# A change to a kernel

A Trainium2 kernel in raw Bass. Each change is traced through the code before it is run; then its result is given, and at the end why.

## The inputs

From the reference program:

~~~python
D_MODEL = 1024
BATCH = 1
SEQ = 512
DEPTH = 1
MEM_LEN = 256
POOL_WINDOWS = (2, 4, 8, 16)
POOL_GROUPS = 4
POOL_GROUP_DIM = D_MODEL // 8
POOL_DIM = POOL_GROUPS * POOL_GROUP_DIM
MLA_HEADS = 8
QK_NOPE_DIM = 128
QK_ROPE_DIM = 64
V_HEAD_DIM = 128
Q_LORA_RANK = 384
KV_LORA_RANK = 256
MLA_V_DIM = MLA_HEADS * V_HEAD_DIM
ROPE_THETA = 10000.0
Q_BLOCK = 128
XATTN_HEADS = 4
XATTN_HEAD_DIM = 128
XATTN_DIM = XATTN_HEADS * XATTN_HEAD_DIM
N_BRANCHES = 3
IN_SPLIT_SIZES = (POOL_DIM, Q_LORA_RANK, KV_LORA_RANK, QK_ROPE_DIM, XATTN_DIM, N_BRANCHES * D_MODEL)
D_IN = sum(IN_SPLIT_SIZES)
N_GROUPS = 4
EXPERTS_PER_GROUP = 8
N_EXPERTS = N_GROUPS * EXPERTS_PER_GROUP
TOP_K = 2
D_EXPERT = D_MODEL // 4
MOE_BLOCK = 128
RMS_EPS = 1e-6
NEG_INF = -1e30
DEPTH_2 = 2
HEAD_DIM = 64
A_Q_HEADS = 8
A_KV_HEADS = 2
WINDOW = 128
B_HEADS = 8
WIN_ROWS = 8
WIN_COLS = 16
QCOLS = 16
KCOLS = QCOLS + WIN_COLS
C_Q_HEADS = 8
C_KV_HEADS = 2
A_Q = A_Q_HEADS * HEAD_DIM
BRANCH_WIDTH = A_Q
def setup_inputs(seed=0):
    out = dict(first_inputs(seed))
    for name, value in second_inputs(seed + 1).items():
        if name != "x":
            out[name + "_2"] = value
    return out
def setup_inputs(seed=0):
    import zlib
    import numpy as np
    out = dict(_drawn_inputs(seed))
    spreads = {}
    factors = {'gate_b': 3.481,
     'q_norm_g': 3.494,
     'mem_norm_g': 3.924,
     'b_router_group': 5.914,
     'b_router_expert': 4.364,
     'ffn1_norm_2': 4.73,
     'mix_norm_2': 8.0,
     'sink_a_2': 8.0,
     'rpb_b_2': 6.037,
     'qnorm_c_2': 8.0,
     'knorm_c_2': 8.0,
     'ffn2_norm_2': 4.974,
     'final_norm_2': 2.728}
    for name, (base, spread) in spreads.items():
        noise = np.random.default_rng([zlib.crc32(name.encode()), seed]).standard_normal(out[name].shape)
        drawn = base * np.exp(spread * noise) if base else spread * noise
        out[name] = __import__('jax').numpy.asarray(drawn.astype(out[name].dtype))
    for name, factor in factors.items():
        out[name] = (out[name] * factor).astype(out[name].dtype)
    return out
~~~

## The kernel

This version passes the check below. Parts that the changes do not touch are left out, as marked.

~~~python
import math
from contextlib import ExitStack, contextmanager
import numpy as np
import concourse.bass as bass
from concourse import mybir
F32 = mybir.dt.float32
F32R = mybir.dt.float32r
I32 = mybir.dt.int32
ALU = mybir.AluOpType
ACT = mybir.ActivationFunctionType
AX = mybir.AxisListType
P = 128
# ... lines 13 to 80 left out
    def next(self, name, k=1):
        self.n[name] = self.n.get(name, 0) + k
        return self.now(name)
# ... lines 84 to 96 left out
        before = dict(self.n)
# ... lines 98 to 142 left out
        self.opens, self.closes, self.to, self.sink = opens, closes, to, sink
class Product:
    def __init__(self, bank, opens, acts, low, after):
        self.bank, self.opens, self.acts, self.low, self.after = bank, opens, acts, low, after
# ... lines 147 to 156 left out
        self.table, self.sink, self.opens, self.closes, self.to, self.late = table, sink, opens, closes, to, late
# ... lines 158 to 171 left out
def build(nc, mem, x, meta, positions, tables, g1, g2, tab, w8, w6, wp, wexp, y, rows_in, rows_out):
# ... lines 173 to 175 left out
    def sem(name):
        return ctx.enter_context(nc.semaphore(name))
    with ctx:
# ... lines 179 to 188 left out
        e_hid_hi = nc.alloc_sbuf_tensor_at("e_hid_hi", [P, PARTS * W_COLS], F32, offset=at)
        at = nc.sbuf_base
        fast_lo = sb("fast_lo", [P, QUAD, 7 * HALF], F32R)
        hid_lo = nc.alloc_sbuf_tensor_at("hid_lo", [P, HID, L], F32R, offset=at)
        e_hid_lo = nc.alloc_sbuf_tensor_at("e_hid_lo", [P, HID * L], F32, offset=at)
        merged = sb("merged", [P, DC, L])
        raw = sb("raw", [P, 2, PANEL * P])
        at = nc.sbuf_base
        w_hi = sb("w_hi", [P, 2, PANEL * P], F32R)
        e_w_hi = nc.alloc_sbuf_tensor_at("e_w_hi", [P, W_COLS], F32, offset=at)
        at = nc.sbuf_base
        w_lo = sb("w_lo", [P, 2, PANEL * P], F32R)
        e_w_lo = nc.alloc_sbuf_tensor_at("e_w_lo", [P, W_COLS], F32, offset=at)
        qb = sb("qb", [P, 4, L])
        kv = sb("kv", [P, 2 * L + 2 * 5 * P])
        kb = kv[:, 0:2 * L].rearrange("p (a c) -> p a c", a=2)
        vb = kv[:, 2 * L:].rearrange("p (a b c) -> p a b c", a=2, b=5)
        s_all = sb("s_all", [P, 4 * BANK])
        s_sb = s_all[:, 0:3 * 5 * P].rearrange("p (a c) -> p a c", c=5 * P)
        slots = s_all[:, 0:(AHEAD + 1) * BANK].rearrange("p (a c) -> p a c", c=BANK)
        at = nc.sbuf_base
        p_all = sb("p_all", [P, 2 * 2 * 3 * P])
        front_hi = nc.alloc_sbuf_tensor_at("front_hi", [P, 3 * BLOCK], F32R, offset=at)
        at_step = nc.alloc_sbuf_tensor_at("at_step", [P, 8, 2 * STEPS], F32R, offset=at + 4 * 1024)
        pT = p_all[:, 0:2 * 5 * P].rearrange("p (a b c) -> p a b c", a=2, b=5)
        t32 = sb("t32", [P, 3, L])
        cs = sb("cs", [P, 2, L])
        at = nc.sbuf_base
        aux = sb("aux", [P, 2, 864])
        front_lo = nc.alloc_sbuf_tensor_at("front_lo", [P, 3 * BLOCK], F32R, offset=at)
        at_column = nc.alloc_sbuf_tensor_at("at_column", [P, 8, P], F32R, offset=at)
        fourth_hi = sb("fourth_hi", [P, BLOCK], F32R)
        fourth_lo = sb("fourth_lo", [P, BLOCK], F32R)
        masks = sb("masks", [P, COLUMNS["band"][1]])
        const = sb("const", [P, RESIDENT])
        p1 = sb("p1", [P, N_G1])
        p2 = sb("p2", [P, N_G2])
        weigh = sb("weigh", [P, 2 * 2 + 2 * 2 + 3 * 2])
        sinks = sb("sinks", [P, 8 + 2 + 2])
        stat = sb("stat", [P, 2, AHEAD + 1])
        share = sb("share", [P, 2 * 4])
        q_root = sb("q_root", [P, 2 * 17])
        nought = sb("nought", [P, 1])
        ps = ctx.enter_context(nc.psum_tensor("ps", [P, 2 * N_ACC, BANK], F32))
        def table(name):
            return const[:, COLUMNS[name][0]:COLUMNS[name][0] + COLUMNS[name][1]]
        ident, ones, pairs = table("ident"), table("ones"), table("pairs")
        route_at = COLUMNS["rising"][0]
        n_route = COLUMNS["before"][0] + P - route_at
        def route_table(name):
            at = COLUMNS[name][0] - route_at
            return masks[:, at:at + COLUMNS[name][1]]
        kr = aux[:, 0, 0:SEQ]
        x_root, mem_root = aux[:, 1, 0:SEQ], aux[:, 0, 0:MEM]
        x_squares, mem_squares = e_hid_lo[:, 4 * L:4 * L + DC * SEQ], e_hid_hi[:, 4 * L:4 * L + DC * MEM]
        mem_raw = qb[:, :, :].rearrange("p a c -> p (a c)")
        hid4_hi = hid_hi[:, 0:4, :].rearrange("p a c -> p (a c)")
        hid4_lo = hid_lo[:, 0:4, :].rearrange("p a c -> p (a c)")
        aux_flat = flat(aux[:, :, :])
        vb_flat = kv[:, 2 * L:]
        keys_tail = vb_flat[:, 0:GRID_W]
        near = vb_flat[0:64, 5 * P:6 * P + META]
        qm = aux_flat[:, META_QUERIES:META_QUERIES + 4 * META]
        const_in = sem("const_in")
        x_in = [sem(f"x_in{i}") for i in range(2)]
        mem_in = sem("mem_in")
        rest_in = sem("rest_in")
        layer_in = sem("layer_in")
        table_in = sem("table_in")
        tab_in = [sem(f"tab_in{i}") for i in range(2)]
        raw_in = [sem(f"raw_in{i}") for i in range(2)]
        hi_done = sem("hi_done")
        lo_done = sem("lo_done")
        acc_full = [sem(f"acc_full{i}") for i in range(N_ACC)]
        acc_free = [sem(f"acc_free{i}") for i in range(N_ACC)]
        src_ready = sem("src_ready")
        squares = sem("squares")
        sums_ready = sem("sums_ready")
        normed_chunk = sem("normed_chunk")
        normed_hi = sem("normed_hi")
        h_ready = sem("h_ready")
        q_ready = sem("q_ready")
        raw_q = sem("raw_q")
        swapped = sem("swapped")
        max_ready = sem("max_ready")
        exp_done = sem("exp_done")
        probs_ready = sem("probs_ready")
        out_hi_done = sem("out_hi_done")
        p_scores = sem("p_scores")
        p_max = sem("p_max")
        p_exp = sem("p_exp")
        p_turned = sem("p_turned")
        p_copied = [sem(f"p_copied{i}") for i in range(2)]
        p_inverse = sem("p_inverse")
        p_spread = sem("p_spread")
        parts_ready = sem("parts_ready")
        gate_ready = sem("gate_ready")
        gate_used = sem("gate_used")
        merged_ready = sem("merged_ready")
        silu_ready = sem("silu_ready")
        hid_ready = sem("hid_ready")
        trig_ready = sem("trig_ready")
        ident_ready = sem("ident_ready")
        weighed = sem("weighed")
        joint_ready = sem("joint_ready")
        pair_in = [sem(f"pair_in{i}") for i in range(2)]
        pair_hi = sem("pair_hi")
        four_hi = sem("four_hi")
        pair_lo_pool = sem("pair_lo_pool")
        pair_lo_dve = sem("pair_lo_dve")
        s_one = sem("s_one")
        s_two = sem("s_two")
        s_three = sem("s_three")
        s_four = sem("s_four")
        product_done = sem("product_done")
        x_added = sem("x_added")
        v_ready = sem("v_ready")
        v_hi = sem("v_hi")
        x_squared = sem("x_squared")
        x_hi = sem("x_hi")
        root_inverse = sem("root_inverse")
        route_in = sem("route_in")
        moe_go = sem("moe_go")
        counts_ready = sem("counts_ready")
        rows_ready = sem("rows_ready")
        h_rows_ready = sem("h_rows_ready")
        rows_sent = sem("rows_sent")
        e_in = [[sem(f"e_in{i}_{j}") for j in range(2 * PARTS)] for i in range(2)]
        o_in = [sem(f"o_in{i}") for i in range(2)]
        o_used = sem("o_used")
        o_silu = sem("o_silu")
        o_done = sem("o_done")
        o_turned = sem("o_turned")
        o_ready = sem("o_ready")
        x_row_in = [sem(f"x_row_in{i}") for i in range(2)]
        x_turned = sem("x_turned")
        x_ready = sem("x_ready")
        up_used = sem("up_used")
        silu_done = sem("silu_done")
        a_done = sem("a_done")
        a_turned = sem("a_turned")
        a_ready = sem("a_ready")
        down_used = sem("down_used")
        y_row = sem("y_row")
        y_row_out = [sem(f"y_row_out{i}") for i in range(2)]
        picked_in = [sem(f"picked_in{i}") for i in range(4)]
        summed = sem("summed")
        y_ready = sem("y_ready")
        y_out = sem("y_out")
        def acc(b, n):
            return ps[:, 2 * b:2 * b + 2, 0:HALF] if n == L else ps[:, 2 * b, 0:n]
        def as_acc(ap, n):
            return ap.rearrange("p (a c) -> p a c", a=2) if n == L else ap
        def acc_flat(b):
            return ps[:, 2 * b:2 * b + 2, :].rearrange("p a c -> p (a c)")
        def rows_of_head(h):
            return slice(64 * h, 64 * h + 64)
        def keys_between(lo, hi):
            return lambda h: kv[rows_of_head(h), L + lo:L + hi]
        def grouped_pairs(kind, meta=True):
            windowed = kind == "a"
            everything = [(keys_between(META, META + 2 * P), 0), (keys_between(META + 2 * P, L + META), 2 * P)]
            pairs = []
            for j in range(4):
                for i in range(4):
                    j0, j1 = (max(0, i - 1), min(4, i + 2)) if windowed else (0, 4)
                    n, at = P * (j1 - j0), [544, 0, 16, 416][i]
# ... lines 356 to 426 left out
        swapped_at = e_hid_lo[:, 0:3 * L].rearrange("p (a c) -> p a c", c=L)
# ... lines 428 to 456 left out
        def out_chunk(kind, base, s):
            where = {"mla": base * 2 + s.to, "mem": base * 2 + (MEM_O + s.to)}[kind]
# ... lines 459 to 519 left out
        def _(pe):
# ... lines 521 to 1040 left out
            def mixer(n, at):
# ... lines 1042 to 1044 left out
                for kind in "abc":
                    if kind == "b":
# ... lines 1047 to 1061 left out
                    else:
# ... lines 1063 to 1080 left out
                        linear(L, h_all(L), ready if kind == "a" else None)
                        if kind == "a":
                            norm_sum(L)
                        linear(n, h_all(n, at))
                        if kind == "a":
# ... lines 1086 to 1088 left out
                        for j in range(4):
                            if j == 3:
                                linear(L, h_all(L))
                            elif kind == "c" or j:
                                linear(n, h_all(n, at))
                            if kind == "c":
# ... lines 1095 to 1097 left out
                        paired_attention(grouped_pairs(kind, meta), GROUPED_A if kind == "a" else GROUPED_C,
# ... lines 1099 to 1112 left out
        def _(act):
            T = Tally()
            def split(m, count, width=PANEL):
                slot = m % 2
                act.wait_ge(raw_in[slot], 16 * count + 16)
                act.activation(w_hi[:, slot, 0:width * P], raw[:, slot, 0:width * P], ACT.Copy).then_inc(hi_done, 1)
# ... lines 1119 to 1129 left out
            def norm(n, n_squares=0, src=None, of=D, to_h=False, to=None):
# ... lines 1131 to 1136 left out
                if to_h:
                    for c in range(DC):
                        act.wait_ge(normed_chunk, T.next("normed"))
                        act.activation(h_hi[:, c, 0:n], t32[:, 2 * (c % 2), 0:n], ACT.Copy).then_inc(normed_hi, 1)
            def attention(steps, kind, base=0):
# ... lines 1142 to 1154 left out
                def turned(t):
# ... lines 1156 to 1160 left out
                    act.activation(pT[:, t % 2, 0:n, 0:s.M], out, ACT.Copy).then_inc(acc_free[ACC_T], 1)
                def high_out(s):
                    b, k = full(ACC_O)
                    T.next("o_hi")
                    act.activation(hid_hi[out_chunk(kind, base, s)], ps[:, 2 * ACC_O + s.to:2 * ACC_O + s.to + 1, :],
                                   ACT.Copy).then_inc(out_hi_done, 1)
# ... lines 1167 to 1174 left out
            def paired_attention(pairs, shape):
# ... lines 1176 to 1182 left out
                def keep(t):
# ... lines 1184 to 1188 left out
                    act.activation(out, src, ACT.Copy).then_inc(p_copied[1], 1)
                def keep_inverse(t):
                    if pairs[t].to == "meta":
                        full(ACC_T)
                        n, src = pairs[t].M, ps[:, 2 * ACC_T + 1, 3 * P:3 * P + pairs[t].M]
                        act.activation(meta_spread(n), src, ACT.Copy).then_inc(p_spread, 1)
                    else:
                        full(ACC_O)
                        act.activation(spread[:, 0:BANK], ps[:, 2 * ACC_O + 1, :], ACT.Copy).then_inc(p_spread, 1)
# ... lines 1198 to 1242 left out
            for c in range(DC):
# ... lines 1244 to 1247 left out
                act.activation(h_hi[:, c, 0:SEQ], t32[:, 2 * (c % 2), 0:SEQ], ACT.Copy).then_inc(normed_hi, 1)
# ... lines 1249 to 1254 left out
            for c in range(DC):
                act.wait_ge(normed_chunk, T.next("normed"))
                act.activation(hid4_hi[:, MEM * c:MEM * (c + 1)], t32[:, 2 * (c % 2), 0:MEM], ACT.Copy).then_inc(normed_hi, 1)
# ... lines 1258 to 1293 left out
            for d in range(DC):
# ... lines 1295 to 1300 left out
                act.activation(h_hi[:, d, 0:SEQ], t32[:, 2 * (d % 2), 0:SEQ], ACT.Copy).then_inc(normed_hi, 1)
            b, k = full()
            T.next("panel")
            act.activation(logits_turned, ps[0:N_GROUPS + EXPERTS, 2 * b, :], ACT.Copy).then_inc(acc_free[b], 1)
# ... lines 1305 to 1308 left out
            for t in range(4):
# ... lines 1310 to 1315 left out
                act.activation(h_rows[t], acc_flat(t), ACT.Copy, scale=token_root[:, t:t + 1]).then_inc(acc_free[t], 1)
                act.drain().then_inc(h_rows_ready, 1)
            T.acc()
            T.acc()
            def keep_rows(s):
# ... lines 1321 to 1323 left out
                act.activation(y_rows[s % 2], acc_flat(2), ACT.Copy).then_inc(y_row, 1)
# ... lines 1325 to 1344 left out
            for t in range(4):
                first = picked[0][t]
                act.wait_ge(picked_in[t], 32)
                act.activation(first, first, ACT.Copy, scale=share[:, t:t + 1]).then_inc(weighed, 1)
            for one in range(2):
                split(PANELS_1 + one, PANELS_1 // 2)
            def high_part(d, n=L):
                act.wait_ge(normed_chunk, T.next("normed"))
                act.activation(h_hi[:, d, 0:n], t32[:, 2 * (d % 2), 0:n], ACT.Copy).then_inc(normed_hi, 1)
# ... lines 1354 to 1356 left out
            def pair_high(p, i):
# ... lines 1358 to 1369 left out
                act.activation(hi_at(i), src, ACT.Copy).then_inc(four_hi if i == S4 else pair_hi, 1)
# ... lines 1371 to 1382 left out
            def finished_chunk(d, gain, n, b=None, then=PANEL, closing=False):
# ... lines 1384 to 1391 left out
                if not closing:
                    act.activation(h_hi[:, d, 0:n], x, ACT.Copy, scale=gain[0][:, gain[1] + d:gain[1] + d + 1]).then_inc(x_hi, 1)
# ... lines 1394 to 1396 left out
            def ffn(layer, n=L, closing=False, second=False):
                def last_high(u, n):
                    act.wait_ge(v_ready, T.next("v"))
                    act.activation(hid_hi[:, u, 0:n], t32[:, u % 2, 0:n], ACT.Copy).then_inc(v_hi, 1)
                def fast_high(k, m, at, count):
                    act.wait_ge(v_ready, T.next("v"))
                    act.activation(fast_hi[:, k, at * m:(at + count) * m], flat(v_halves(m)[:, at:at + count, :]),
                                   ACT.Copy).then_inc(v_hi, 1)
# ... lines 1405 to 1407 left out
                    for u in range(units):
                        closes = u == units - 1
                        j = u % 2
                        b, k = full(3 if u == 1 and g == 0 else 0)
                        if u == 0 and g == 0:
                            sum_root(n, 2)
                            if not second:
                                act.dma_start(p2[:, :], g2[layer, :, :]).then_inc(layer_in, 16)
                        T.next("panel")
                        if fast and closes:
                            pair_high(0, S2)
                            pair_high(0, A12)
                        else:
                            split(T.n["panel"] + 1, T.half("panel", 1), LAST_UNITS if closes else PANEL)
                        act.wait_ge(acc_free[b], k + 1)
                        act.activation(s_sb[:, j, 0:n], s_sb[:, j, 0:n], ACT.Silu).then_inc(silu_ready, 1)
                        if fast and closes:
                            full(1)
                            T.next("panel")
                        else:
                            last_of_panel(1, LAST_UNITS if closes else PANEL)
                        if fast:
                            m = n // 2
                            if u % 2 == 0:
                                fast_high(u // 2, m, 0, 2)
                            else:
                                fast_high(u // 2, m, 2, 2)
                                fast_high(u // 2, m, 4, 3)
                            if u == units - 3:
                                pair_high(0, A11)
                                pair_high(0, S1)
                            if u == units - 2:
                                pair_high(0, S3)
                                pair_high(0, S4)
                            if closes:
                                pair_high(0, A22)
                                fast_pairs()
                        else:
                            last_high(u, n)
                gain = (p2, G2["next"] if second else G2["mix"])
                if not second:
                    act.wait_ge(layer_in, 16 * (layer + 1))
                for d in range(DC):
                    if d == DC - 2:
                        T.turn = 0
                    finished_chunk(d, gain, n, 2 + d % 2 if d < DC - 2 else None, LAST_UNITS if d < DC - 2 else PANEL, closing)
            def mixer(layer, n, at):
                meta = n == L
                for kind in "abc":
                    if kind != "b":
                        table_at = COLUMNS["cos_" + kind][0]
                        act.dma_start(flat(cs[:, :, :]), tables[:, table_at:table_at + 2 * L]).then_inc(table_in, 16)
                    if kind == "b":
                        with T.loop(act, 2, **(PAIRED_LOOP if meta else CLOSING_LOOP)) as g:
                            for c in range(2):
                                for half in range(2):
                                    act.dma_start(aux[:, half, 0:3 * TABLE_COLS],
                                                  tab[bass.ds(layer * 8 + g * 4 + (2 * c + half), 1), :, :]
                                                  .rearrange("h p n -> (h p) n")).then_inc(tab_in[half], 16)
                                several(2)
                                T.next("raw")
                                T.acc(0)
                                several(1)
                                b, k = full()
                                act.activation(vb_flat[:, P * FIRST_TILE:P * (FIRST_TILE + 8)], acc_flat(b), ACT.Copy).then_inc(acc_free[b], 1)
                                paired_attention(blocked_pairs(meta), BLOCKED_B)
                    else:
                        def head_squares(c):
                            act.wait_ge(raw_q, T.next("raw"))
                            v = t32[:, c % 3, :]
                            if c and meta:
                                act.activation(meta_squares[:, META * (c - 1):META * c], v[:, 0:META], ACT.Square)
                            cols = slice(at if c else 0, L)
                            act.activation(squares_of(c)[:, cols], v[:, cols], ACT.Square).then_inc(squares, 1)
                        def query_root(j):
                            b, k = full()
                            if j == 3 and meta:
                                act.activation(q_root[0:4 * META, 32:34], ps[0:4 * META, 2 * b, 8:10], ACT.Sqrt,
                                               bias=table("eps")[0:4 * META], scale=1.0 / 64)
                            act.activation(q_root[:, 8 * j:8 * j + 8], ps[:, 2 * b, 0:8], ACT.Sqrt,
                                           bias=table("eps"), scale=1.0 / 64).then_inc(acc_free[b], 1)
                        def swap(c):
# ... lines 1490 to 1496 stand in the diff
                            for c in range(5):
                                act.wait_ge(raw_q, T.next("raw"))
                                swap(c)
                                several(1)
                            T.next("raw")
                        else:
                            head_squares(0)
                            swap(0)
                            several(1)
                            head_squares(1)
                            swap(1)
                            b, k = full()
                            root(b, as_acc(k_root, L), L, 64)
                            for j in range(4):
                                several(1)
                                if j < 3:
                                    head_squares(j + 2)
                                    swap(j + 2)
                                query_root(j)
                            T.next("raw")
                        T.acc(ACC_O)
                        paired_attention(grouped_pairs(kind, meta), GROUPED_A if kind == "a" else GROUPED_C)
                    merge(n, False)
                for d in range(DC):
                    finished_chunk(d, (p2, G2["ffn2"]), n)
            act.dma_start(masks[:, :], tables[:, COLUMNS["band"][0]:COLUMNS["band"][0] + COLUMNS["band"][1]])\
               .then_inc(table_in, 16)
            for b in range(N_ACC):
                act.wait_ge(src_ready, T.next("src"))
                if b == 0:
                    act.dma_start(near, tables[0:64, COLUMNS["near"][0]:COLUMNS["near"][0] + COLUMNS["near"][1]])\
                       .then_inc(table_in, 16)
                for c in (2 * b, 2 * b + 1):
                    act.activation(last_squares(c), X[:, c, :], ACT.Square).then_inc(squares, 1)
                high_part(b)
            for c in range(N_ACC, DC):
                high_part(c)
            T.acc()
            b, k = full()
            root(b, last_root, SEQ, D)
            T.next("raw", 2 * MEM_LOOP["raw"] + 1 + MLA_PAIRS * MLA_LOOP["raw"])
            for layer in range(LAYERS):
                closing = layer == LAYERS - 1
                n, at = (SEQ, META) if closing else (L, 0)
                ffn(layer)
                mixer(layer, n, at)
                ffn(layer, n, closing, True)
            sum_root(SEQ)
        @block.vector
        def _(ve):
            T = Tally()
            def full(b=None):
                b, k = T.acc(b)
                ve.wait_ge(acc_full[b], k)
                return b, k
            def skip(b=None):
                return T.acc(b)
            def settle():
                ve.drain()
            def rows(ap, n):
                return as_acc(ap, n)
            def two_parts(hi, lo, value, signal):
                ve.tensor_scalar(hi, value, 1.0, None, ALU.mult)
                settle()
                ve.tensor_tensor(lo, value, hi.bitcast(F32), ALU.subtract).then_inc(signal, 1)
            def norm_tail(n, src, gain, chunks, write):
                b, k = skip()
                ve.wait_ge(acc_free[b], k + 1)
                ve.reciprocal(t32[:, 1, 0:n], t32[:, 1, 0:n])
                settle()
                for c in range(chunks):
                    write(c, src(c), p_of(gain, c), t32[:, 1, 0:n])
            def p_of(gain, c):
                tile, at = gain
                return tile[:, at + c:at + c + 1]
            def to_parts(hi, lo, n):
                def write(c, v, g, r):
                    y = t32[:, 2 * (c % 2), 0:n]
                    ve.scalar_tensor_tensor(y, v, g, r, ALU.mult, ALU.mult)
                    settle()
# ... lines 1577 to 1584 left out
            def norm_of_summed(n, src, gain, write, layer=None):
                ve.drain().then_inc(sums_ready, 1)
# ... lines 1587 to 1615 left out
            def scaled_raw(out, use=None, n=L, at=0):
                scaled(out, use, n, at)
                ve.drain().then_inc(raw_q, 1)
# ... lines 1619 to 1623 left out
            def copy_raw(out, n):
                copy(out, n)
                ve.drain().then_inc(raw_q, 1)
# ... lines 1627 to 1644 left out
            def attention(steps, kind, base=0):
                def first(t):
# ... lines 1647 to 1660 left out
                    ve.drain().then_inc(acc_free[b], 1)
# ... lines 1662 to 1675 left out
                def finish(s):
                    b, k = skip(ACC_O)
                    at = out_chunk(kind, base, s)
# ... lines 1679 to 1820 left out
            def route():
# ... lines 1822 to 1859 left out
                ve.drain().then_inc(root_inverse, 1)
# ... lines 1861 to 1877 left out
                ve.drain().then_inc(max_ready, 1)
# ... lines 1879 to 1946 left out
                ve.drain().then_inc(counts_ready, 1)
# ... lines 1948 to 2010 left out
            with T.loop(ve, 2, **MEM_LOOP) as g:
                for hd in range(2):
                    scaled_x(qb[:, hd, 0:SEQ])
                for hd in range(2):
                    scaled_mem(kb[:, hd, 0:MEM])
                    scaled_mem(t32[:, hd, 0:MEM])
                    ve.drain().then_inc(raw_q, 1)
# ... lines 2018 to 2021 left out
                ve.drain().then_inc(q_ready, 1)
# ... lines 2023 to 2048 left out
            ve.drain().then_inc(src_ready, 1)
# ... lines 2050 to 2053 left out
            ve.drain().then_inc(sums_ready, 1)
# ... lines 2055 to 2065 left out
            ve.drain().then_inc(raw_q, 1)
# ... lines 2067 to 2076 left out
            with T.loop(ve, MLA_PAIRS, **MLA_LOOP) as g:
# ... lines 2078 to 2084 left out
                ve.drain().then_inc(q_ready, 1)
# ... lines 2086 to 2137 left out
            ve.drain().then_inc(sums_ready, 1)
            ve.tensor_scalar(ident_r, ident, 1.0, None, ALU.mult).then_inc(ident_ready, 1)
            ve.wait_ge(route_in, 16)
            ve.drain().then_inc(moe_go, 1)
# ... lines 2142 to 2185 left out
            def finished_chunk(d, gain, n, closing=False):
# ... lines 2187 to 2193 left out
                if d == DC - 1:
                    ve.drain().then_inc(sums_ready, 1)
# ... lines 2196 to 2248 left out
            def ffn(gain, finish=False, n=L, closing=False, layer=None):
# ... lines 2250 to 2289 left out
                def last_unit(u):
# ... lines 2291 to 2293 left out
                    ve.drain().then_inc(v_ready, 1)
                    ve.wait_ge(v_hi, T.next("v"))
                    ve.tensor_tensor(hid_lo[:, u, 0:n], v, hid_hi[:, u, 0:n].bitcast(F32), ALU.subtract).then_inc(hid_ready, 1)
                def first_lows():
                    pair_low(0, S2)
                    pair_low(0, S4)
                def second_sum():
                    pair_sum(1, S3)
                for g in range(FAST_GROUPS):
                    for u in range(FAST_UNITS):
                        closes = u == FAST_UNITS - 1
                        if u == FAST_UNITS - 2:
                            for i in (S3, S2, S4):
                                pair_sum(0, i)
                        if closes:
                            pair_low(0, S3)
                        fast_unit(u, u == 0 and g == 0, 3 if u == 1 and g == 0 else 0, first_lows if closes else None,
                                  second_sum if closes else None)
                        if finish and g == 0:
                            if u == 0:
                                invert_final()
                            elif u <= DC // 2:
                                scale_final(2 * u - 2)
                                scale_final(2 * u - 1)
                    fast_pairs(n)
                for u in range(LAST_UNITS):
                    last_unit(u)
                ve.memset(merged[:, 0, :], EPS * D / P)
                if layer is not None:
                    ve.wait_ge(layer_in, 16 * (layer + 1))
                for d in range(DC):
                    if d == DC - 2:
                        T.turn = 0
                    add_to_x(n, d, 0.5, cols=slice(L - n, L), b=2 + d % 2 if d < DC - 2 else None)
                    finished_chunk(d, gain, n, closing)
            def mixer(n, at):
                meta = n == L
                ve.tensor_scalar(sinks[:, 0:10], p2[:, G2["sink"]:G2["sink"] + 10], -1.0, None, ALU.mult)
                ve.tensor_scalar(sinks[:, 10:11], p2[:, G2["qn"]:G2["qn"] + 1], 64 ** -0.5, None, ALU.mult)
                ve.tensor_scalar(sinks[:, 11:12], p2[:, G2["qn_other"]:G2["qn_other"] + 1], 64 ** -0.5, None, ALU.mult)
                settle()
                def blocks_first(ap):
                    return ap.rearrange("p (r b c) -> p b r c", b=4, c=WIN_COLS)
                for kind in "abc":
                    if kind == "b":
                        with T.loop(ve, 2, **(PAIRED_LOOP if meta else CLOSING_LOOP)) as g:
                            for c in range(2):
                                v_raw, q_raw = t32[:, 0, :], qb[:, 1, :]
                                scaled(v_raw)
                                settle()
                                for b in range(4):
                                    ve.tensor_copy(v_blocks[:, BLOCK_KEYS * b:BLOCK_KEYS * (b + 1)]
                                                   .rearrange("p (r c) -> p r c", c=KEY_COLS),
                                                   in_blocks(v_raw[:, META:L])[:, :, BLOCK_FROM[b]:BLOCK_FROM[b] + KEY_COLS])
                                ve.drain().then_inc(raw_q, 1)
                                b, k = full()
                                ve.scalar_tensor_tensor(rows(q_raw[:, at:L], n), acc(b, n), 64 ** -0.5, rows(inverse[:, at:L], n),
                                                        ALU.mult, ALU.mult).then_inc(acc_free[b], 1)
                                settle()
                                ve.tensor_copy(qb[:, 0, META:L].rearrange("p (b r c) -> p b r c", b=4, c=WIN_COLS),
                                               blocks_first(q_raw[:, META:L]))
                                if meta:
                                    ve.tensor_copy(qb[:, 0, 0:META], q_raw[:, 0:META])
                                b, k = full(0)
                                meta_values(b, 0).then_inc(acc_free[b], 1)
                                b, k = full()
                                ve.tensor_tensor(rows(kb[:, 1, :], L), acc(b, L), rows(inverse, L), ALU.mult)
                                for at_tail in range(8, 8 + 3 * META, META):
                                    tail = ve.tensor_tensor(keys_tail[:, at_tail:at_tail + META], ps[:, 2 * b, 0:META],
                                                            inverse[:, 0:META], ALU.mult)
                                tail.then_inc(acc_free[b], 1)
                                ve.drain().then_inc(q_ready, 1)
                                skip()
                                for half in range(2):
                                    ve.wait_ge(tab_in[half], T.next("tab%d" % half) * 16)
                                def chunk(to, c=c, g=g):
                                    cols, count = (slice(0, META), META) if to == "meta" else (slice(META, L), BANK)
                                    return (slice(None), bass.ds(g * 2 + (O4 + c), 1), cols), weighted[:, :, 0:count]
                                paired_attention(blocked_pairs(meta), BLOCKED_B, chunk)
                        merge(n, False, False, kind == "c", at)
                        continue
                    ve.wait_ge(table_in, T.next("table") * 16 + 2 * 16)
# ... lines 2376 to 2382 stand in the diff
                        m, to = (n, at) if c else (L, 0)
                        swapped_part(c, s_sb[:, 1, :])
                        turn_sum(t32[:, c % 3, to:L], s_sb[:, 1, to:L], m,
                                 [(slice(0, P), qb[:, c - 1, to:L] if c else kb[:, 1, :])],
                                 turned_cos if kind == "c" and c == 0 else None, to)
                        settle()
                    def key_norm(b, k):
                        ve.wait_ge(acc_free[b], k + 1)
                        ve.reciprocal(k_root, k_root)
                        settle()
                        ve.tensor_tensor(kb[:, 1, :], kb[:, 1, :], k_root, ALU.mult)
                    def keys_behind():
                        ve.tensor_copy(keys_tail[:, 0:META], kb[:, 1, 0:META])
                    if kind == "a":
                        use = full()
                        invert_root()
                        ve.memset(merged[:, :, :], 0.0)
                        scaled_raw(t32[:, 0, :], use)
                        scaled_raw(t32[:, 1, at:L], None, n, at)
                        scaled_raw(t32[:, 2, at:L], None, n, at)
                        rotate(0)
                        keys_behind()
                        rotate(1)
                        for c in range(2, 4):
                            scaled_raw(t32[:, (c + 1) % 3, at:L], None, n, at)
                            rotate(c)
                        ve.drain().then_inc(q_ready, 1)
                        scaled_raw(v_raw)
                    else:
                        key_gain, query_gain = p2[:, G2["kn"]:G2["kn"] + 1], sinks[:, 10:11]
                        ve.tensor_scalar(turned_cos, cs[:, 0, :], key_gain, None, ALU.mult)
                        ve.tensor_scalar(turned_sin, cs[:, 1, :], p2[:, G2["kn_other"]:G2["kn_other"] + 1], None, ALU.mult)
                        settle()
                        ve.tensor_scalar(cs[:, 0, :], cs[:, 0, :], query_gain, None, ALU.mult)
                        ve.tensor_scalar(cs[:, 1, :], cs[:, 1, :], sinks[:, 11:12], None, ALU.mult)
                        settle()
                        scaled_raw(t32[:, 0, :])
                        scaled_raw(t32[:, 1, at:L], None, n, at)
                        sums = skip()
                        rotate(0)
                        key_norm(*sums)
                        for c in range(1, 4):
                            scaled_raw(t32[:, (c + 1) % 3, at:L], None, n, at)
                            sums = skip()
                            rotate(c)
                        keys_behind()
                        ve.wait_ge(acc_free[sums[0]], sums[1] + 1)
                        ve.reciprocal(q_root[:, 0:24], q_root[:, 0:24])
                        settle()
                        ve.tensor_scalar(q_root[:, 0:24], q_root[:, 0:24], -1.0, None, ALU.mult)
                        ve.drain().then_inc(q_ready, 1)
                        scaled_raw(v_raw)
                        sums = skip()
                    swapped_part(4, t32[:, 2, :])
                    def chunks(to):
                        if to == "meta":
                            return ((slice(None), slice(O4, O4 + 4), slice(0, META)),
                                    weighted[:, 0, 0:4 * META].rearrange("p (a c) -> p a c", c=META))
                        return (slice(None), slice(O4 + to, O4 + to + 1), slice(META, L)), weighted[:, :, 0:BANK]
                    def values():
                        copy_values(ACC_O)
                        ve.drain().then_inc(q_ready, 1)
                    def last_queries():
                        turn_sum(t32[:, 1, at:L], t32[:, 2, at:L], n, [(slice(0, P), qb[:, 3, at:L])], None, at)
                        if kind == "c":
                            roots = q_root[:, 24:34 if meta else 32]
                            ve.wait_ge(acc_free[sums[0]], sums[1] + 1)
                            ve.reciprocal(roots, roots)
                            settle()
                            ve.tensor_scalar(roots, roots, -1.0, None, ALU.mult)
                        settle()
                        if meta:
                            ve.tensor_copy(qm.rearrange("p (a c) -> p a c", c=META), qb[:, 0:4, 0:META]).then_inc(q_ready, 1)
                        else:
                            ve.drain().then_inc(q_ready, 1)
                    paired_attention(grouped_pairs(kind, meta), GROUPED_A if kind == "a" else GROUPED_C, chunks, values,
                                     last_queries)
                    merge(n, False, False, kind == "c", at)
                settle()
                ve.memset(merged[:, 0, :], EPS * D / P)
# ... lines 2463 to 2471 left out
            for b in range(N_ACC):
# ... lines 2473 to 2478 left out
                ve.drain().then_inc(src_ready, 1)
                if b < 2:
                    scaled_chunk(b)
            for c in range(DC):
# ... lines 2483 to 2486 left out
                if c == DC - 4:
                    b, k = full()
                    ve.tensor_scalar(joint_sum[0:rows_n, :], ps[0:rows_n, 2 * b, :], 1.0 / rows_n, None, ALU.mult)
                    ve.drain().then_inc(joint_ready, 1)
# ... lines 2491 to 2494 left out
                    ve.drain().then_inc(sums_ready, 1)
# ... lines 2496 to 2762 left out
    after = np.where(p[None, :] <= p[:, None], 0, NEG)
    put("causal", np.concatenate([np.zeros((P, SEQ - P)), after], axis=1))
    before = np.where(p[None, :] >= p[:, None], 0, NEG)
# ... lines 2766 to 2782 left out
def weight_stream(a):
    out, deep, fast = [], [], []
    def cols(w, n, k_chunks, width=P):
# ... lines 2786 to 2845 left out
    for l in range(LAYERS):
# ... lines 2847 to 2855 left out
        for n, kind in enumerate("abc"):
            q = at[kind]
            if kind == "b":
# ... lines 2859 to 2862 left out
            else:
                within = HALVES if kind == "c" else np.arange(64)
# ... lines 2865 to 2868 left out
            merge(w_in, gates + D * n, br[n] if kind == "b" else rows_of_pairs(br[n]), False)
# ... lines 2870 to 2890 left out
    which = []
# ... lines 2892 to 2901 left out
        which.append(np.concatenate([at, last_row], axis=1))
    which = np.concatenate(which, axis=1)
# ... lines 2904 to 2924 left out
def kernel(**inputs):
# ... lines 2926 to 2929 left out
    args = {k: nc.dram_tensor("in_" + k, v.shape, mybir.dt.from_np(v.dtype), kind="ExternalInput").ap()
            for k, v in arrays.items()}
    y = nc.dram_tensor("out_y", (P, DC, SEQ), F32, kind="ExternalOutput").ap()
# ... lines 2933 to 2938 left out
~~~

## The check

Each version is built for the chip and then run in the instruction-level simulator with its race detector on. The run must end, and the outputs must be finite and agree with the reference within bounds. A version can fail by a data race, a semaphore race, a deadlock, NaN or inf, wrong values, a read of memory that it has not written, or a refusal by the build. The simulator fills memory that was never written with NaN and refuses most reads of bytes that still belong to an earlier tile. The race detector takes semaphore waits and drains, with what follows from them, as order. Queue order serves between TensorE's matmuls and transposes, except in the row-tile case below; on another engine it does not order a compute instruction's write after an earlier compute instruction's read, whatever the distance. It also counts as data races, when nothing orders them, two engines on one PSUM bank and 32-partition quadrant, reads included; two matmuls from different row tiles of one tiling mode into one bank and quadrant; and two Pool instructions in which different Q7 cores both read or both write the same 16 partitions, the cores being counted from each operand's start partition. A wait on an engine's compute instruction covers its earlier compute instructions. Most reads of SBUF or PSUM bytes last written under another tensor's name are refused, padding included.

## Change 1, to the kernel above

~~~diff
--- before.py
+++ after.py
@@ -1490,7 +1490,7 @@
                             cols = slice(at if c else 0, L)
                             for to in range(4):
                                 rows_to, rows_from = slice(32 * to, 32 * to + 32), slice(32 * (to ^ 1), 32 * (to ^ 1) + 32)
-                                act.activation(swapped_at[rows_to, c % 3, cols], t32[rows_from, c % 3, cols], ACT.Copy).then_inc(swapped, 1)
+                                act.dma_start(swapped_at[rows_to, c % 3, cols], t32[rows_from, c % 3, cols]).then_inc(swapped, 16)
                         several(1)
                         if kind == "a":
                             sum_root()
@@ -2376,7 +2376,7 @@
                     v_raw = aux_flat[:, 0:L]
                     def swapped_part(c, tmp):
                         to = at if c else 0
-                        ve.wait_ge(swapped, T.next("swapped", 4))
+                        ve.wait_ge(swapped, T.next("swapped", 64))
                         sin = turned_sin if kind == "c" and c == 0 else cs[:, 1, :]
                         ve.tensor_tensor(tmp[:, to:L], swapped_at[:, c % 3, to:L], sin[:, to:L], ALU.mult)
                     def rotate(c):
~~~

### Trace

1. Hunk one, in ACT's `swap(c)`: each of four ACT copies of 32 partitions into `swapped_at[rows_to, c % 3, cols]` from `t32[rows_from, c % 3, cols]` becomes a DMA on ACT's queue, and `swapped` rises by 16 per block instead of 1. Hunk two, in DVE's `swapped_part`: the wait's step goes from 4 to 64. Buffers: `swapped_at` (a view of `e_hid_lo`) and `t32`; semaphore `swapped`. No PSUM bank changes hands.

2. Is each operand legal for a DMA? Both sides are SBUF. `t32` is made by `sb("t32", [P, 3, L])` beside explicitly F32R buffers, and `swapped_at` is cut from `e_hid_lo`, declared F32. The plain DMA takes the place of a Copy, with no transpose or accumulate. Each side has 32 partitions in dim 0 and contiguous columns, so few descriptors. Nothing here calls for a refusal.

3. Is the sum right? Four blocks times 16 make 64 per `c`, and `T.next("swapped", 64)` asks for 64, 128, 192, 256, 320 over the five values of `c` if the tally starts at zero. Any use of `swapped` in omitted lines cannot be checked. Five chunks, two kinds and DEPTH_2 = 2 layers give 1280 if LAYERS is that depth. The totals agree, so no wait asks for more than arrives and no hang follows.

4. Is the source complete before the DMA reads it? `scaled_raw` ends in `ve.drain().then_inc(raw_q, 1)`, and ACT does `act.wait_ge(raw_q, T.next("raw"))` before `swap(c)`, in the loop for kind a or in `head_squares` for kind c. The issuing queue has passed that wait, so the DMA's read follows the DVE write.

5. Is the destination free? At c = 3, slot 0 is rewritten. DVE issues `rotate(0)` before the `scaled_raw` for c = 3, whose drain precedes the `raw_q` increment that ACT awaits. DVE's slot 0 read is therefore done. c = 4 follows the same way after `rotate(1)`: `scaled_raw(v_raw)` comes after the drain for `q_ready`.

6. How far ahead may ACT issue? Kind a on DVE: `scaled_raw(t32[:, 0, :], use)`, then slot 1, then slot 2, and only then `rotate(0)`. So three `raw_q` increments come before the first wait on `swapped`. ACT's loop is `wait_ge(raw_q)`, `swap(c)`, `several(1)`. It may issue blocks 0 to 3 (c = 0), 4 to 7 (c = 1) and 8 to 11 (c = 2), all while DVE sits before or at its wait for 64. ACT has no printed wait for a `swapped` DMA to finish; DVE's is the only one. The body of `several` is left out, but the raw panels that it serves are signalled by `raw_in`, another semaphore.

7. Does ACT's queue order finish c = 0 before c = 1 counts? Formerly the copies ran on ACT, a strict FIFO queue, and a count of 4 meant the first four copies. Now the DMA page of the Trainium skill says that completion is not FIFO per issuing engine: a DMA is split over up to 16 rings that finish independently, and two DMAs in flight on one semaphore can fill each other's count. With 32 partitions, k can be 16. Up to 192 increments may be in flight against a threshold of 64.

8. Concrete case: blocks 0 to 2 give 48, block 3 has 10 of 16 landed, and block 4 gives 6. The value is 64, `ve.wait_ge(swapped, 64)` passes, and `ve.tensor_tensor(tmp[:, to:L], swapped_at[:, c % 3, to:L], ...)` reads partitions that block 3 is still to write. The wait for 64 can be met by different sets of increments. The read itself is then unordered with that block too, so a data race comes with it.

9. Does a middle or last trip escape? After `rotate(0)` DVE signals c = 3, while c = 1 and c = 2 may still be open, so the wait for 128 has the same ambiguity. In kind c, `scaled_raw` for slots 0 and 1 precede `rotate(0)`, and ACT runs `swap(0)`, `several(1)`, `head_squares(1)`, `swap(1)`; there again two groups overlap. The last wait, 320, needs every increment and is sound.

10. Ranking: arithmetic, legality and buffer reuse hold. The ambiguous wait, first met at c = 0 of kind a, is structural, since nothing printed orders group 1's increments after DVE's wait. The data race on `swapped_at` is its consequence. The forecast is a semaphore race, with a data-race report as the nearest alternative.

Verdict before the run: it fails with a semaphore race (chance of passing: 6 in 100).

### Result

The version failed with a semaphore race.

~~~text
SemaphoreRace: DVE (I-25298) waits for semaphore $129 swapped >= 64, which can be met by Activation (I-20371) (incremented it to 16), Activation (I-20372) (incremented it to 32), Activation (I-20373) (incremented it to 48), Activation (I-20374) (incremented it to 64) and also by Activation (I-20379) (incremented it to 80), Activation (I-20380) (incremented it to 96), Activation (I-20381) (incremented it to 112), Activation (I-20382) (incremented it to 128): on hardware the wait may pass after either.
~~~

## Trying a fix

Steps 7 and 8 found it: DVE I-25298's wait for 64 should count Activation I-20371 to I-20374, but I-20379 to I-20382, counted to 128, may fill it. ACT must finish each group before issuing another; a drain keeps its earlier squares covered by `swapped`.

~~~diff
--- before.py
+++ after.py
@@ -1489,7 +1489,9 @@
                         def swap(c):
                             cols = slice(at if c else 0, L)
+                            act.drain()
                             for to in range(4):
                                 rows_to, rows_from = slice(32 * to, 32 * to + 32), slice(32 * (to ^ 1), 32 * (to ^ 1) + 32)
                                 act.dma_start(swapped_at[rows_to, c % 3, cols], t32[rows_from, c % 3, cols]).then_inc(swapped, 16)
+                            act.wait_ge(swapped, T.next("swapped", 64))
                         several(1)
                         if kind == "a":
~~~

Each group's 64 increments land before ACT issues the next, so both engines' waits have one meaning, and later ACT work follows the DMAs. The drain puts `head_squares` before them, so DVE's wait again covers its `t32` reads. DVE signals `raw_q` without needing later ACT work, so no cycle appears. The risks are ACT's tally for `swapped`, likely zero at first, and a buffer race in a left-out line. Chance of passing: 86 in 100.

The patched version passed the check.

The run confirms that no race is left in the simulator; the patched version was not run on a chip. The patch cures the fault with more order than needed. "ACT must finish each group before issuing another" is too strong: by the printed order a semaphore per slot would also settle the counts. It gives up overlap between groups and of ACT's later work with the DMAs. In kind a the drain has no `head_squares` to cover, and neither added line was tested alone.

## Why change 1 failed

The DMA page of the Trainium skill gives the rule: two DMAs in flight on one semaphore can fill each other's count. An increment the wait does not count is safe when ordered after the wait, or after the increments it counts. Before the change the increments sat on ACT copies, which complete in that engine's FIFO order. A chip could be harmed: the page reports stale reads from this pattern on trn2.

The trace in hindsight. The forecast was right. Step 7 decided it, and step 8's case adds up: 48 + 10 + 6 = 64.

Step 9 is false in "After `rotate(0)` DVE signals c = 3": in kind a that signal follows `rotate(1)`, hence the wait for 128. The ambiguity at 128 stands through c = 2 alone.

Step 5 closes c = 4 with "`scaled_raw(v_raw)`", the sixth `raw_q`; the fifth is `scaled_raw(t32[:, (c + 1) % 3, at:L], None, n, at)` at c = 3.

Step 10's "buffer reuse" holding overlooks the kind c Square reads of `t32`, likely overwritten by `turn_sum`, whose body is left out; no run tried the kind c DMAs without a drain once the semaphore race was gone, and the patched version drains before each group. The run of the patched version reports no data race of the kind named in steps 8 and 10. Step 3 rested on left-out lines for other uses of `swapped`.

To carry over. When engine copies become DMAs, check whether a second group can be issued on the same semaphore before either the first group's wait has passed or all the increments that it counts have landed. Check too which earlier reads by that engine the old increment covered, since a DMA's increment does not vouch for them unless the engine has drained or waited for them before it issues the DMA.
